# A change to a kernel

A Trainium2 kernel in Tile. Each change is traced through the code before it is run; then its result is given, and at the end why.

## The inputs

From the reference program:

~~~python
D_MODEL = 1024
BATCH = 1
SEQ = 1024
DEPTH = 2
CTX_LEN = 256
GRID_W = 64
MIX_WIDTH = D_MODEL
ATTN_HEADS = 4
ATTN_QK_DIM = 64
ATTN_V_DIM = 2 * ATTN_QK_DIM
Q_W = ATTN_HEADS * 2 * ATTN_QK_DIM
ATTN_WIDTH = ATTN_HEADS * ATTN_V_DIM
CONV_WIDTH = MIX_WIDTH - ATTN_WIDTH
CONV_GROUPS = 8
CONV_K = 3
K_OFF = Q_W
V_OFF = 2 * Q_W
B_OFF = V_OFF + ATTN_WIDTH
C_OFF = B_OFF + CONV_WIDTH
X_OFF = C_OFF + CONV_WIDTH
EVEN_IN = X_OFF + CONV_WIDTH
CHUNK = 128
CMLP_GROUPS = 4
CMLP_WIDTH = MIX_WIDTH
N_EXPERTS = 16
EXPERT_HIDDEN = D_MODEL
CAPACITY_FACTOR = 2
ROPE_THETA = 10000.0
NORM_EPS = 1e-6
Q_BLOCK = 128
N_EVEN = (DEPTH + 1) // 2
N_ODD = DEPTH // 2
kernel_name = "hybrid_diffattn_shortconv_chunkmlp_ecmoe_dit"
_first_inputs = setup_inputs
~~~

## The kernel

This version passes the check below. Parts that the changes do not touch are left out, as marked.

~~~python
from contextlib import ExitStack
import concourse.bass as bass
import concourse.tile as tile
from concourse import mybir
F32 = mybir.dt.float32
F32R = mybir.dt.float32r
BF = mybir.dt.bfloat16
I32 = mybir.dt.int32
AF = mybir.ActivationFunctionType
OP = mybir.AluOpType
AX = mybir.AxisListType
PSUM = bass.MemoryType.PSUM
DRAM = bass.MemoryType.DRAM
P = 128
D = 1024
KC = 8
SEQ = 1024
NT = 8
CTX = 256
NCT = 2
HEADS = 4
NE = 16
CAP = 128
EPS = 1e-6
ARENA = 52 * 1024 - 64
SHAPES = {
    "sizes": (D, SEQ, CTX),
}
class Buf:
    def __init__(self, arena, off, words, ap):
        self.arena, self.off, self.words, self.ap = arena, off, words, ap
    def free(self):
        self.arena.release(self.off, self.words)
    def alias(self, shape, dt):
        return self.arena.view(self.off, shape, dt)
    def __getitem__(self, k):
        return self.ap[k]
class Arena:
    def __init__(self, nc, ctx, words):
        self.nc = nc
        self.base = (nc.sbuf_base + 63) // 64 * 64
        ctx.enter_context(nc.sbuf_tensor("arena", [P, words], F32))
        self.count = 0
        self.segs = [[0, words, 0]]
        self.clock = 0
        self.zone = {}
    def _find(self, words, lo, hi, at=False):
        grid = min(words & -words, 1024)
        best = None
        segs = [[max(s, lo), min(s + n, hi), t] for s, n, t in self.segs if s < hi and s + n > lo]
        for i, (first, last, _) in enumerate(segs):
            for start in range(lo if at else (first + grid - 1) // grid * grid, last, grid):
                stamp, end = 0, start
                for s, e, t in segs[i:]:
                    if (s != end and end != start) or end - start >= words:
                        break
                    stamp, end = max(stamp, t), e
                if end - start >= words and (best is None or (stamp, start) < best):
                    best = (stamp, start)
        return best
    @staticmethod
    def words(shape, dt):
        n = 1
        for s in shape:
            n *= s
        return n, ((n if dt != BF else (n + 1) // 2) + 15) // 16 * 16
    def room(self, shape, zone):
        return self._find(self.words(shape, F32)[1], *self.zone[zone]) is not None
    def alloc(self, shape, dt=F32, zone="work", at=None):
        n, words = self.words(shape, dt)
        if zone == "work" and words <= 64:
            zone = "tiny"
        if at is not None:
            best = self._find(words, at, at + words, True)
        else:
            best = self._find(words, *self.zone[zone])
        if best is None:
            raise RuntimeError(f"no room for {words} in {zone} {at} {self.zone.get(zone)}: {self.segs}")
        off = best[1]
        self._take(off, words)
        ap = self.view(off, shape, dt)
        return Buf(self, off, words, ap)
    def view(self, off, shape, dt):
        n, _ = self.words(shape, dt)
        self.count += 1
        t = self.nc.alloc_sbuf_tensor_at(f"buf{self.count}", [P, n], dt, offset=self.base + 4 * off)
        ap = t.ap()
        names = "abcd"[:len(shape)]
        if len(shape) > 1:
            ap = ap.rearrange(f"p ({' '.join(names)}) -> p {' '.join(names)}", **dict(zip(names, shape)))
        return ap
    def _take(self, off, words):
        out = []
        for s, n, t in self.segs:
            e = s + n
            if e <= off or s >= off + words:
                out.append([s, n, t])
                continue
            if s < off:
                out.append([s, off - s, t])
            if e > off + words:
                out.append([off + words, e - off - words, t])
        self.segs = out
    def release(self, off, words):
        self.clock += 1
        self.segs.append([off, words, self.clock])
        self.segs.sort()
class Net:
    def __init__(self, tc, ctx, a, out, manual=False):
# ... lines 110 to 112 left out
        ps = ctx.enter_context(tc.tile_pool(name="ps", bufs=1, space=PSUM))
        dr = ctx.enter_context(tc.tile_pool(name="dr", bufs=1, space=DRAM))
        self.A = Arena(self.nc, ctx, ARENA)
        self.PS = ps.tile([P, 8, 512], F32, name="psum")
        self.X = dr.tile([SEQ, D], F32, name="xbuf")
        self.H2 = dr.tile([SEQ, D], F32, name="h2buf")
        self.QD = dr.tile([NT, P, HEADS, 3, P], F32, name="qbuf")
        self.MD = dr.tile([NT, P, KC, 2, P], F32, name="mixbuf")
        self.MR = dr.tile([2, 4, D], F32, name="modrows")
        self.dbg = {}
    def bank(self, b, n=1):
        return self.PS[:, b:b + n, :].rearrange("p a b -> p (a b)")
    def split(self, hi, lo, src):
        self.nc.scalar.copy(hi, src)
        self.nc.vector.tensor_tensor(out=lo, in0=src, in1=hi.bitcast(F32), op=OP.subtract)
    def bcast_load(self, dst, src_row, n):
        self.nc.sync.dma_start(dst, bass.AP(tensor=src_row.tensor, offset=src_row.offset,
                                            ap=[[0, P], [1, n]]))
    def rsqrt(self, dst, ss, scale, n):
        nc, A = self.nc, self.A
        w = A.alloc([3, n])
        v, i, t = w[:, 0], w[:, 1], w[:, 2]
        nc.vector.tensor_scalar(v, ss, scale, EPS, op0=OP.mult, op1=OP.add)
        nc.vector.tensor_scalar(i.bitcast(I32), v.bitcast(I32), 1, None, op0=OP.logical_shift_right)
        nc.vector.tensor_scalar(dst.bitcast(I32), i.bitcast(I32), -1.0, float(0x5F3759DF),
                                op0=OP.mult, op1=OP.add)
        for _ in range(3):
            nc.vector.tensor_tensor(out=t, in0=dst, in1=dst, op=OP.mult)
            nc.vector.scalar_tensor_tensor(t, t, -0.5, v, op0=OP.mult, op1=OP.mult)
            nc.vector.scalar_tensor_tensor(dst, t, 1.5, dst, op0=OP.add, op1=OP.mult)
        w.free()
    def constants(self):
        nc, A, a = self.nc, self.A, self.a
        self.ident = A.alloc([P], zone="const")
        ij = A.alloc([P])
        nc.gpsimd.iota(ij.ap.bitcast(I32), pattern=[[1, P]], base=0, channel_multiplier=-1)
        nc.vector.tensor_scalar(self.ident.ap, ij.ap.bitcast(I32), 0.0, None, op0=OP.is_equal)
        self.before = A.alloc([P], BF, zone="const")
        nc.vector.tensor_scalar(self.before.ap, ij.ap.bitcast(I32), 0.0, None, op0=OP.is_gt)
        ij.free()
        self.ones = A.alloc([P], BF, zone="const")
        nc.vector.memset(self.ones.ap, 1.0)
        self.onec = A.alloc([1], zone="const")
        nc.vector.memset(self.onec.ap, 1.0)
        self.iota = A.alloc([P], zone="const")
        nc.gpsimd.iota(self.iota.ap, pattern=[[1, P]], base=0, channel_multiplier=0,
                       allow_small_or_imprecise_dtypes=True)
        self.part = A.alloc([1], zone="const")
        nc.gpsimd.iota(self.part.ap, pattern=[[0, 1]], base=0, channel_multiplier=1,
                       allow_small_or_imprecise_dtypes=True)
        rows = A.alloc([P])
        nc.vector.memset(rows.ap, 0.0)
        def put(r, n, ap):
            nc.sync.dma_start(rows[r:r + n, :], ap)
        put(0, 8, a["c"].rearrange("o (k p) -> (o k) p", p=P))
        put(8, 8, a["c_ctx"].rearrange("(k p) -> k p", p=P))
        put(16, 16, a["norm1"].rearrange("l (k p) -> (l k) p", p=P))
        put(32, 12, a["even_conv_w"].rearrange("o i (k p) -> (o i k) p", p=P))
        put(44, 1, a["even_subln"])
        for l in range(2):
            put(48 + 16 * l, 16, a["b_mod"][l, 0:2 * D].rearrange("(k p) -> k p", p=P))
        pt = self.bank(7)[:, :P]
        nc.tensor.transpose(pt, rows.ap, self.ident.ap)
        self.cols = A.alloc([P], zone="const")
        nc.scalar.copy(self.cols.ap, pt)
        rows.free()
        self.sc = A.alloc([2, KC], zone="const")
        nc.scalar.activation(self.sc.ap, self.cols[:, 0:16].rearrange("p (s k) -> p s k", s=2), AF.Silu)
        self.subln = A.alloc([1], zone="const")
        nc.vector.tensor_scalar(self.subln.ap, self.cols[:, 44:45], 1.0 - 0.2, None, op0=OP.mult)
        lam = A.alloc([4, 64])
        self.bcast_load(lam.ap, a["even_lambda"], 256)
        pr = A.alloc([2, 64])
        v = lam.ap.rearrange("p (a b) n -> p a b n", a=2)
        nc.vector.tensor_tensor(out=pr.ap, in0=v[:, :, 0], in1=v[:, :, 1], op=OP.mult)
        s2 = A.alloc([2])
        nc.vector.tensor_reduce(out=s2.ap, in_=pr.ap, axis=AX.X, op=OP.add)
        e2 = A.alloc([2])
        nc.scalar.activation(e2.ap, s2.ap, AF.Exp)
        self.neglam = A.alloc([1], zone="const")
        nc.vector.tensor_tensor(out=self.neglam.ap, in0=e2[:, 1:2], in1=e2[:, 0:1], op=OP.subtract)
        nc.vector.tensor_scalar(self.neglam.ap, self.neglam.ap, -0.2, None, op0=OP.add)
        for b in (lam, pr, s2, e2):
            b.free()
    def first_mods(self):
        nc, A, a = self.nc, self.A, self.a
        pm = self.bank(6)[:, :32].rearrange("p (n s) -> p n s", s=2)
        tiles = []
        for b in range(8):
            w = A.alloc([KC, 256], zone="big")
            nc.sync.dma_start(w.ap, a["w_mod"][0].rearrange("(k p) n -> p k n", p=P)[:, :, b * 256:(b + 1) * 256])
            tiles.append(w)
        for b in range(8):
            for j in range(2):
                for k in range(KC):
                    nc.tensor.matmul(pm[:, 2 * b + j, :], tiles[b][:, k, j * P:(j + 1) * P], self.sc[:, :, k],
                                     start=(k == 0), stop=(k == KC - 1))
            tiles[b].free()
        m = A.alloc([16, 2])
        nc.vector.tensor_tensor(out=m.ap, in0=pm, in1=self.cols[:, 48:64, None].to_broadcast([P, 16, 2]), op=OP.add)
        self.shift, self.scale = {}, {}
        for s in range(2):
            sh, sc = A.alloc([KC], zone="const"), A.alloc([KC], zone="const")
            nc.vector.tensor_copy(sh.ap, m[:, 0:8, s])
            nc.vector.scalar_tensor_tensor(sc.ap, m[:, 8:16, s], 1.0, self.cols[:, 16:24], op0=OP.add, op1=OP.mult)
            self.shift[0, s], self.scale[0, s] = sh, sc
        m.free()
    def late_mods(self):
        nc, A, a = self.nc, self.A, self.a
        passes = ((0, 2 * D), (0, 4 * D), (1, 0), (1, 2 * D), (1, 4 * D))
        steps = [(l, c0, k, c) for l, c0 in passes for k in range(KC) for c in (0, D)]
        tiles, accs = {}, {}
        def fetch(i):
            if i >= len(steps):
                return
            l, c0, k, c = steps[i]
            w = A.alloc([D])
            nc.sync.dma_start(w.ap, a["w_mod"][l, k * P:(k + 1) * P, c0 + c:c0 + c + D])
            tiles[i] = w
        for i in range(2):
            fetch(i)
        for i, (l, c0, k, c) in enumerate(steps):
            if k == 0 and c == 0:
                acc = A.alloc([2 * D])
                nc.vector.memset(acc.ap, 0.0)
                nc.sync.dma_start(acc[0:1, :], a["b_mod"][l:l + 1, c0:c0 + 2 * D])
            fetch(i + 2)
            w = tiles.pop(i)
            nc.vector.scalar_tensor_tensor(acc[:, c:c + D], w.ap, self.sc[:, 0, k:k + 1], acc[:, c:c + D],
                                           op0=OP.mult, op1=OP.add)
            w.free()
            yield
            if k < KC - 1 or c == 0:
                continue
            if c0:
                for j in range(4):
                    pr = self.bank(7)[0:1, :]
                    nc.tensor.matmul(pr, self.onec.ap, acc[:, j * 512:(j + 1) * 512], start=True, stop=True)
                    row = A.alloc([512])
                    cols = slice((j % 2) * 512, (j % 2 + 1) * 512)
                    if c0 == 4 * D and j < 2:
                        g = A.alloc([512])
                        nc.sync.dma_start(g[0:1, :], a["norm2"][l:l + 1, cols])
                        nc.vector.scalar_tensor_tensor(row[0:1, :], pr, 1.0, g[0:1, :], op0=OP.add, op1=OP.mult)
                        g.free()
                    else:
                        nc.scalar.copy(row[0:1, :], pr)
                    nc.gpsimd.dma_start(self.MR[l:l + 1, (c0 - 2 * D) // D + j // 2, cols], row[0:1, :])
                    row.free()
                    yield
            else:
                pc = self.bank(7)[:, :16]
                for j in range(16):
                    nc.tensor.matmul(pc[:, j:j + 1], acc[:, j * P:(j + 1) * P], self.onec.ap, start=True, stop=True)
                sh, sc = self.shift[1, 0], self.scale[1, 0]
                nc.vector.tensor_copy(sh.ap, pc[:, 0:8])
                nc.vector.scalar_tensor_tensor(sc.ap, pc[:, 8:16], 1.0, self.cols[:, 24:32], op0=OP.add, op1=OP.mult)
                yield
            acc.free()
    def xn_tile(self, src, dst, banks):
        nc, A = self.nc, self.A
        x = A.alloc([D])
        nc.sync.dma_start(x.ap, src)
        sq = A.alloc([D])
        st = A.alloc([2])
        nc.scalar.activation(sq.ap, x.ap, AF.Square, accum_out=st[:, 0:1])
        self.rsqrt(st[:, 1:2], st[:, 0:1], 1.0 / D, 1)
        nc.vector.tensor_scalar(sq.ap, x.ap, st[:, 1:2], None, op0=OP.mult)
        pt = self.bank(banks, 2).rearrange("p (k n) -> p k n", k=KC)
        for k in range(KC):
            nc.tensor.transpose(pt[:, k, :], sq[:, k * P:(k + 1) * P], self.ident.ap)
        nc.scalar.copy(dst, pt)
        for b in (x, sq, st):
            b.free()
    def modulate(self, hi, lo, xn, scale, shift, n):
        nc, A = self.nc, self.A
        for k in range(KC):
            t = A.alloc([n])
            nc.scalar.activation(hi[:, k], xn[:, k], AF.Identity, bias=shift[:, k:k + 1], scale=scale[:, k:k + 1])
            nc.vector.tensor_scalar(t.ap, xn[:, k], scale[:, k:k + 1], shift[:, k:k + 1], op0=OP.mult, op1=OP.add)
            nc.vector.tensor_tensor(out=lo[:, k], in0=t.ap, in1=hi[:, k].bitcast(F32), op=OP.subtract)
            t.free()
    def conv_weights(self, cc):
        nc, A, a = self.nc, self.A, self.a
        w = {}
        for name, off in (("c", 2048), ("x", 2560), ("b", 1536)):
            raw = A.alloc([KC, P], zone="big")
            nc.sync.dma_start(raw.ap, a["even_w_in"][0].rearrange("(k p) n -> p k n", p=P)
                              [:, :, off + cc * P:off + (cc + 1) * P])
            hi, lo = A.alloc([KC, P], F32R, zone="big"), A.alloc([KC, P], F32R, zone="big")
            self.split(hi.ap, lo.ap, raw.ap)
            raw.free()
            w[name] = (hi, lo)
        return w
    def fmm(self, out, w, hT, n0, n):
        nc = self.nc
        (wh, wl), (hh, hl) = w, hT
        for k in range(KC):
            r = slice(n0, n0 + n)
            nc.tensor.matmul(out, wl[:, k, :], hh[:, k, r], start=(k == 0), stop=False)
            nc.tensor.matmul(out, wh[:, k, :], hl[:, k, r], start=False, stop=False)
            nc.tensor.matmul(out, wh[:, k, :], hh[:, k, r], start=False, stop=(k == KC - 1))
    def conv(self, cc, w, step):
        nc, A = self.nc, self.A
        bk = {"c": 0, "x": 2, "b": 4}
        for name in ("c", "x", "b"):
            for blk in range(2):
                self.fmm(self.bank(bk[name] + blk), w[name], self.hT, blk * 512, 512)
                step()
        gc = A.alloc([SEQ])
        nc.scalar.copy(gc.ap, self.bank(0, 2))
        u = A.alloc([SEQ])
        nc.vector.tensor_tensor(out=u.ap, in0=self.bank(2, 2), in1=gc.ap, op=OP.mult)
        y = gc
        cw = [self.cols[:, 32 + 4 * i + cc:33 + 4 * i + cc] for i in range(3)]
        nc.vector.tensor_scalar(y.ap, u.ap, cw[1], None, op0=OP.mult)
        nc.vector.scalar_tensor_tensor(y[:, 1:], u[:, :-1], cw[0], y[:, 1:], op0=OP.mult, op1=OP.add)
        nc.vector.scalar_tensor_tensor(y[:, :-1], u[:, 1:], cw[2], y[:, :-1], op0=OP.mult, op1=OP.add)
        nc.vector.tensor_tensor(out=y.ap, in0=self.bank(4, 2), in1=y.ap, op=OP.mult)
        m = A.alloc([2, SEQ], F32R)
        self.split(m[:, 0], m[:, 1], y.ap)
        for i in range(2):
            nc.gpsimd.dma_start(self.MD[:, :, HEADS + cc, i, :].rearrange("t p n -> p t n"),
                                m[:, i].bitcast(F32).rearrange("p (t n) -> p t n", t=NT))
        for b in (gc, u, m):
            b.free()
        for hi, lo in w.values():
            hi.free()
            lo.free()
    def head_weights(self, off, zone="big"):
        nc, A, a = self.nc, self.A, self.a
        raw = A.alloc([KC, P], zone=zone)
        nc.sync.dma_start(raw.ap, a["even_w_in"][0].rearrange("(k p) n -> p k n", p=P)[:, :, off:off + P])
        hi, lo = A.alloc([KC, P], F32R, zone=zone), A.alloc([KC, P], F32R, zone=zone)
        self.split(hi.ap, lo.ap, raw.ap)
        raw.free()
        return hi, lo
    def rope(self, dst, src, blk, scale):
        nc, A = self.nc, self.A
        r = slice(blk * 512, (blk + 1) * 512)
        kf = A.alloc([512])
        rot = A.alloc([512])
        nc.scalar.activation(kf.ap, src, AF.Copy, scale=scale)
        nc.vector.stream_shuffle(rot.ap, kf.ap, [(i + 16) % 32 for i in range(32)])
        nc.vector.tensor_tensor(out=rot.ap, in0=rot.ap, in1=self.sin[:, r], op=OP.mult)
        nc.vector.tensor_tensor(out=kf.ap, in0=kf.ap, in1=self.cos[:, r], op=OP.mult)
        nc.vector.tensor_tensor(out=dst, in0=kf.ap, in1=rot.ap, op=OP.add)
        kf.free()
        rot.free()
    def q_pass(self, h, w, step):
        nc, A = self.nc, self.A
        for blk in range(2):
            b = self.bank(2 * (h % 2) + blk)
            self.fmm(b, w, self.hT, blk * 512, 512)
            q = A.alloc([512])
            self.rope(q.ap, b, blk, 0.125)
            o = A.alloc([4, 3, P], F32R)
            q4 = q.ap.rearrange("p (t n) -> p t n", t=4)
            for m in range(2):
                s, d = slice(64 * m, 64 * m + 64), slice(64 - 64 * m, 128 - 64 * m)
                nc.scalar.copy(o[s, :, m, :], q4[s])
                nc.scalar.copy(o[d, :, m, :], q4[s])
                nc.vector.tensor_tensor(out=o[s, :, 2, :], in0=q4[s], in1=o[s, :, m, :].bitcast(F32), op=OP.subtract)
            nc.gpsimd.dma_start(self.QD[blk * 4:blk * 4 + 4, :, h].rearrange("t p i n -> p t i n"), o.ap.bitcast(F32))
            q.free()
            o.free()
            step()
        for x in w:
            x.free()
    def v_pass(self, w):
        nc = self.nc
        wh, wl = w
        for t in range(NT + NCT):
            hh, hl = self.hT if t < NT else self.cT
            r = slice((t % NT) * P, (t % NT + 1) * P)
            b = self.bank(4 + t % 2)
            for k in range(KC):
                nc.tensor.matmul(b, hl[:, k, r], wh[:, k, :], start=(k == 0), stop=False)
                nc.tensor.matmul(b, hh[:, k, r], wl[:, k, :], start=False, stop=False)
                nc.tensor.matmul(b, hh[:, k, r], wh[:, k, :], start=False, stop=(k == KC - 1))
            self.split(self.V[:, 0, t, :], self.V[:, 1, t, :], b)
    def k_pass(self, h, w):
        nc, A = self.nc, self.A
        kr = A.alloc([SEQ + CTX])
        for blk in range(2):
            b = self.bank(2 * (h % 2) + blk)
            self.fmm(b, w, self.hT, blk * 512, 512)
            self.rope(kr[:, blk * 512:(blk + 1) * 512], b, blk, 1.0)
        b = self.bank(4 + h % 2)[:, :CTX]
        self.fmm(b, w, self.cT, 0, CTX)
        nc.scalar.copy(kr[:, SEQ:], b)
        for m in range(2):
            s, d = slice(64 * m, 64 * m + 64), slice(64 - 64 * m, 128 - 64 * m)
            kt = self.kT[:, h, m, :]
            nc.scalar.copy(kt[s], kr[s, :])
            nc.vector.tensor_tensor(out=kt[d], in0=kr[s, :], in1=kt[s].bitcast(F32), op=OP.subtract)
        kr.free()
        for x in w:
            x.free()
    def layer0_mix(self):
        nc, A, a = self.nc, self.A, self.a
        A.zone["big"], A.zone["work"] = (20480, 38400), (38400, 49152)
        hh, hl = A.alloc([KC, SEQ], F32R, at=0), A.alloc([KC, SEQ], F32R, at=8192)
        ch, cl = A.alloc([KC, CTX], F32R, at=16384), A.alloc([KC, CTX], F32R, at=18432)
        self.cos, self.sin = A.alloc([SEQ], at=49152), A.alloc([SEQ], at=50176)
        self.hT, self.cT = (hh, hl), (ch, cl)
        xn_t, xn_c = hl.alias([KC, SEQ], F32), cl.alias([KC, CTX], F32)
        def xn(t):
            self.xn_tile(a["x"][0, t * P:(t + 1) * P, :], xn_t[:, :, t * P:(t + 1) * P], 2 * (t % 2))
        for t in range(4):
            xn(t)
        self.first_mods()
        w = self.conv_weights(0)
        for t in range(4, 8):
            xn(t)
        self.shift[1, 0], self.scale[1, 0] = A.alloc([KC], zone="const"), A.alloc([KC], zone="const")
        for b in range(2):
            r = slice(b * 512, (b + 1) * 512)
            self.modulate(hh[:, :, r], hl[:, :, r], xn_t[:, :, r], self.scale[0, 0], self.shift[0, 0], 512)
        nc.sync.dma_start(self.cos.ap, a["rope_cos"])
        nc.sync.dma_start(self.sin.ap, a["rope_sin"])
        mods = self.late_mods()
        def step(n):
            for _ in range(n):
                next(mods, None)
        for cc in range(4):
            wn = self.conv_weights(cc + 1) if cc < 3 else None
            self.conv(cc, w, lambda: step(3))
            w = wn
        self.V = A.alloc([2, NT + NCT, 512], F32R, at=20480)
        A.zone["big"] = (30720, 38400)
        qw = [self.head_weights(0)]
        for h in range(HEADS):
            if h < 3:
                qw.append(self.head_weights((h + 1) * P))
            self.q_pass(h, qw[h], lambda: step(3))
        for _ in mods:
            pass
        for t in range(NCT):
            self.xn_tile(a["ctx"][0, t * P:(t + 1) * P, :], xn_c[:, :, t * P:(t + 1) * P], 6)
        self.modulate(ch.ap, cl.ap, xn_c, self.scale[0, 1], self.shift[0, 1], CTX)
        A.zone["big"], A.zone["work"], A.zone["raw"] = (30720, 38912), (46080, 49152), (38912, 40960)
        vw = self.convert_block(*self.load_block(a["even_w_in"][0], 1024, 4))
        A.zone["big"] = (40960, 46080)
        kw = [self.head_weights(512)]
        self.v_pass(vw)
        for x in vw:
            x.free()
        self.kT = A.alloc([HEADS, 2, SEQ + CTX], F32R, at=30720)
        for h in range(HEADS):
            if h < 3:
                kw.append(self.head_weights(512 + (h + 1) * P))
            self.k_pass(h, kw[h])
        for b in (hh, hl, ch, cl, self.cos, self.sin):
            b.free()
    def load_block(self, src, c0, nraw, zone="raw"):
        kk = KC // nraw
        raws = []
        def load(i):
            raw = self.A.alloc([kk, 512], zone=zone)
            self.nc.sync.dma_start(raw.ap, src.rearrange("(k p) n -> p k n", p=P)[:, i * kk:(i + 1) * kk, c0:c0 + 512])
            raws.append(raw)
        return load, raws, nraw
    def convert_block(self, load, raws, nraw):
        A = self.A
        hi, lo = A.alloc([KC, 512], F32R, zone="big"), A.alloc([KC, 512], F32R, zone="big")
        kk = KC // nraw
        for i in range(nraw):
            while len(raws) <= i:
                load(len(raws))
            self.split(hi[:, i * kk:(i + 1) * kk], lo[:, i * kk:(i + 1) * kk], raws[i].ap)
            raws[i].free()
        return hi, lo
    def attention(self):
        nc, A, a = self.nc, self.A, self.a
        NK = SEQ + CTX
        A.zone["work"], A.zone["raw"] = (0, 20480), (40960, 49152)
        blocks = [self.load_block(a["w_out"][0], 512 * n, 2) for n in range(2)]
        for load, _, n in blocks:
            for i in range(n):
                load(i)
        KB = ((0, 512), (512, 512), (1024, 256))
        units = [(t, h) for t in range(NT) for h in range(HEADS)]
        qts, st, osb = {}, {}, {}
        def load_q(t):
            q = A.alloc([HEADS, 3, P], F32R)
            nc.sync.dma_start(q.ap.bitcast(F32), self.QD[t])
            qts[t] = q
        def scores(u):
# ... lines 502 to 510 left out
            for m in range(2):
                S = self.bank(3 * m, 3)
                s = slice(64 * m, 64 * m + 64)
                for c0, n in KB:
                    nc.tensor.matmul(S[:, c0:c0 + n], q[:, h, m, :], self.kT[:, h, m, c0:c0 + n],
                                     start=True, stop=False)
                    nc.tensor.matmul(S[:, c0:c0 + n], q[s, h, 2, :], self.kT[s, h, m, c0:c0 + n],
                                     start=False, stop=True)
            for m in range(2):
                S = self.bank(3 * m, 3)[:, :NK]
                nc.vector.tensor_reduce(out=sm[:, 0, m:m + 1], in_=S, axis=AX.X, op=OP.max, negate=True)
                nc.scalar.activation(p[:, m], S, AF.Exp, bias=sm[:, 0, m:m + 1], accum_out=sm[:, 1, m:m + 1])
            nc.vector.reciprocal(sm[:, 2, :], sm[:, 1, :])
            nc.vector.tensor_copy(st[t][:, 0, h:h + 1], sm[:, 2, 0:1])
            nc.vector.tensor_scalar(sm[:, 3, 0:1], sm[:, 1, 0:1], sm[:, 2, 1:2], self.neglam.ap,
                                    op0=OP.mult, op1=OP.mult)
            nc.vector.scalar_tensor_tensor(p[:, 0], p[:, 1], sm[:, 3, 0:1], p[:, 0], op0=OP.mult, op1=OP.add)
            sm.free()
            return p
        def values(u, p):
            t, h = units[u]
            aT = A.alloc([2, 10, P], F32R)
            for g, n in ((0, 4), (4, 4), (8, 2)):
                b = self.bank(6 + (g // 4) % 2).rearrange("p (j n) -> p j n", n=P)[:, :n, :]
                for j in range(n):
                    nc.tensor.transpose(b[:, j, :], p[:, 0, (g + j) * P:(g + j + 1) * P], self.ident.ap)
                self.split(aT[:, 0, g:g + n], aT[:, 1, g:g + n], b)
            p.free()
            o = self.bank(7)[:, :P]
            for j in range(10):
                r = slice(h * P, (h + 1) * P)
                nc.tensor.matmul(o, aT[:, 1, j], self.V[:, 0, j, r], start=(j == 0), stop=False)
                nc.tensor.matmul(o, aT[:, 0, j], self.V[:, 1, j, r], start=False, stop=False)
                nc.tensor.matmul(o, aT[:, 0, j], self.V[:, 0, j, r], start=False, stop=(j == 9))
            aT.free()
            nc.scalar.copy(osb[t][:, h, :], o)
            sq = A.alloc([P])
            nc.scalar.activation(sq.ap, o, AF.Square, accum_out=st[t][:, 1, h:h + 1])
            sq.free()
            if h == HEADS - 1:
                finish(t)
        def finish(t):
            s, o = st[t], osb[t]
# ... lines 554 to 560 left out
            for h in range(HEADS):
                nc.tensor.transpose(b[:, h, :], o[:, h, :], self.ident.ap)
            y = A.alloc([HEADS, P])
            nc.vector.tensor_scalar(y.ap, b, self.subln.ap, None, op0=OP.mult)
            m = A.alloc([HEADS, 2, P], F32R)
            self.split(m[:, :, 0, :], m[:, :, 1, :], y.ap)
            nc.gpsimd.dma_start(self.MD[t, :, 0:HEADS], m.ap.bitcast(F32))
            for x in (y, m, s, o, qts[t]):
# ... lines 569 to 583 left out
        nc, A, a = self.nc, self.A, self.a
# ... lines 585 to 591 left out
        def router(t, h2):
            pt = self.bank(4, 2).rearrange("p (k n) -> p k n", k=KC)
            for k in range(KC):
                nc.tensor.transpose(pt[:, k, :], h2[:, k * P:(k + 1) * P], self.ident.ap)
            hT = A.alloc([KC, P])
            nc.scalar.copy(hT.ap, pt)
            for k in range(KC):
                nc.tensor.matmul(pl[:, t, :], hT[:, k, :], wr[:, k, :], start=(k == 0), stop=(k == KC - 1))
            nc.scalar.copy(self.probs[:, t, :], pl[:, t, :])
            hT.free()
            h2.free()
# ... lines 603 to 640 left out
        nc, A = self.nc, self.A
# ... lines 642 to 661 left out
        nc, A = self.nc, self.A
# ... lines 663 to 687 left out
        sh = A.alloc([P])
# ... lines 689 to 706 left out
        acc = A.alloc([2, NT + 1, NE], BF)
# ... lines 708 to 710 left out
        pc = self.bank(7)[:, :256].rearrange("p (i n) -> p i n", i=2)
# ... lines 712 to 746 left out
        nc, A, a = self.nc, self.A, self.a
# ... lines 748 to 756 left out
        def pump():
            while stream and A.room([2, D], "ring"):
                e, m, i = stream.pop(0)
                raw = A.alloc([2, D], zone="ring")
                nc.sync.dma_start(raw.ap, a[m][l, e, i * 256:(i + 1) * 256, :].rearrange("(j p) n -> p j n", p=P))
                raws[e, m, i] = raw
        self.pump = pump
    def moe(self, l):
        nc, A, a = self.nc, self.A, self.a
# ... lines 766 to 768 left out
        G, XT, H = {}, {}, {}
# ... lines 770 to 788 left out
        def to_cols(src):
            hi, lo = A.alloc([KC, P], F32R), A.alloc([KC, P], F32R)
            for g in range(2):
                b = self.bank(6 + g).rearrange("p (j n) -> p j n", n=P)
                for j in range(4):
                    k = 4 * g + j
                    nc.tensor.transpose(b[:, j, :], src[:, k * P:(k + 1) * P], self.ident.ap)
                self.split(hi[:, 4 * g:4 * g + 4], lo[:, 4 * g:4 * g + 4], b)
            return hi, lo
# ... lines 798 to 816 left out
        def gate(e, mid=None):
            product(e, "w_gate", XT[e], 4, mid)
            s = A.alloc([D])
            nc.scalar.activation(s.ap, self.bank(4, 2), AF.Silu)
            H[e] = s
        def up(e, mid=None):
            product(e, "w_up", XT[e], 2, mid)
            s = H[e]
            nc.vector.scalar_tensor_tensor(s.ap, s.ap, G[e][1].ap, self.bank(2, 2), op0=OP.mult, op1=OP.mult)
            for b in XT.pop(e):
                b.free()
        def turn(e):
            s = H[e]
            H[e] = to_cols(s.ap)
            s.free()
        def down(e):
            product(e, "w_down", H[e], 0)
            for b in H.pop(e):
                b.free()
            xg, val, idx = G.pop(e)
            y = A.alloc([D])
            nc.vector.tensor_tensor(out=y.ap, in0=self.bank(0, 2), in1=g2.ap, op=OP.mult)
            nc.gpsimd.indirect_dma_start(out=self.X,
                                         out_offset=bass.IndirectOffsetOnAxis(ap=idx.ap.bitcast(I32)[:, :1], axis=0),
                                         in_=y.ap, in_offset=None, compute_op=OP.add)
            for b in (y, val, idx):
                b.free()
        def cols(e):
            XT[e] = to_cols(G[e][0].ap)
            G[e][0].free()
        def ahead(e):
            def f():
                if e < NE:
                    cols(e)
                if e + 1 < NE:
                    prep(e + 1)
            return f
# ... lines 854 to 859 left out
            def nxt(e=e):
                if e + 2 < NE:
                    prep(e + 2)
                if e + 1 < NE:
                    cols(e + 1)
# ... lines 865 to 872 left out
    def layer1_mix(self):
        nc, A, a = self.nc, self.A, self.a
        hh, hl = A.alloc([KC, SEQ], F32R, at=0), A.alloc([KC, SEQ], F32R, at=8192)
        A.zone["big"], A.zone["work"], A.zone["raw"] = (16384, 32768), (43008, 51200), (40960, 43008)
        def block(src, c0):
            return self.convert_block(*self.load_block(src, c0, 4))
        xn_t = hl.alias([KC, SEQ], F32)
# ... lines 880 to 887 left out
        vn = A.alloc([D])
# ... lines 889 to 893 left out
        wsT = A.alloc([2, 4, P], F32R)
# ... lines 895 to 898 left out
        bsT = A.alloc([4])
# ... lines 900 to 903 left out
        V = A.alloc([NT, D], at=32768)
        def tok(t, w, b):
            wh, wl = w
            r = slice(t * P, (t + 1) * P)
            for k in range(KC):
                nc.tensor.matmul(b, hl[:, k, r], wh[:, k, :], start=(k == 0), stop=False)
                nc.tensor.matmul(b, hh[:, k, r], wl[:, k, :], start=False, stop=False)
                nc.tensor.matmul(b, hh[:, k, r], wh[:, k, :], start=False, stop=(k == KC - 1))
        def spatial(t, vh, vl):
            o = self.bank(4, 2)
            for g in range(4):
                r = slice(g * 256, (g + 1) * 256)
                nc.tensor.matmul(o[:, r], wsT[:, 1, g], vh[:, r], start=True, stop=False)
                nc.tensor.matmul(o[:, r], wsT[:, 0, g], vl[:, r], start=False, stop=False)
                nc.tensor.matmul(o[:, r], wsT[:, 0, g], vh[:, r], start=False, stop=True)
                nc.scalar.activation(V[:, t, r], o[:, r], AF.Identity, bias=bsT[:, g:g + 1])
            vh.free()
            vl.free()
        n = 0
        prev = None
        for half in range(2):
            wn = block(win, D + 512) if half == 0 else block(win, 0)
            for t in range(NT):
# ... lines 927 to 931 left out
                if half == 1:
                    if prev is not None:
                        spatial(*prev)
                    sq, st = A.alloc([D]), A.alloc([2])
                    nc.scalar.activation(sq.ap, V[:, t], AF.Square, accum_out=st[:, 0:1])
                    self.rsqrt(st[:, 1:2], st[:, 0:1], 1.0 / D, 1)
                    nc.vector.scalar_tensor_tensor(sq.ap, V[:, t], st[:, 1:2], vn.ap, op0=OP.mult, op1=OP.mult)
                    vh, vl = A.alloc([D], F32R), A.alloc([D], F32R)
                    self.split(vh.ap, vl.ap, sq.ap)
                    sq.free()
                    st.free()
# ... lines 943 to 948 left out
        def turn(t):
            b = self.bank(4, 2).rearrange("p (k n) -> p k n", k=KC)
            for k in range(KC):
                nc.tensor.transpose(b[:, k, :], V[:, t, k * P:(k + 1) * P], self.ident.ap)
            r = slice(t * P, (t + 1) * P)
            self.split(hh[:, :, r], hl[:, :, r], b)
        prev2 = None
        for half in range(2):
            if half == 0:
                wn = block(win, 512)
                spatial(*prev)
            else:
                wo.append(block(a["w_out"][1], 0))
            for t in range(NT):
                b = self.bank(n % 4)
                n += 1
                tok(t, w, b)
                r = slice(half * 512, (half + 1) * 512)
                u = A.alloc([512])
                nc.scalar.activation(u.ap, b, AF.Gelu)
                nc.vector.tensor_tensor(out=V[:, t, r], in0=V[:, t, r], in1=u.ap, op=OP.mult)
                u.free()
                if half == 1:
                    if prev2 is not None:
                        turn(prev2)
                    prev2 = t
            for x in w:
                x.free()
            w = wn
        turn(prev2)
        V.free()
        wo.append(block(a["w_out"][1], 512))
        for x in (vn, wsT, bsT):
            x.free()
        return hh, hl, wo
    def final(self):
        nc, A, a = self.nc, self.A, self.a
        fn = A.alloc([D])
        self.bcast_load(fn.ap, a["final_norm"], D)
        for t in range(NT):
            x = A.alloc([D])
            nc.sync.dma_start(x.ap, self.X[t * P:(t + 1) * P, :])
            sq, st = A.alloc([D]), A.alloc([2])
            nc.scalar.activation(sq.ap, x.ap, AF.Square, accum_out=st[:, 0:1])
            self.rsqrt(st[:, 1:2], st[:, 0:1], 1.0 / D, 1)
            nc.vector.scalar_tensor_tensor(x.ap, x.ap, st[:, 1:2], fn.ap, op0=OP.mult, op1=OP.mult)
            nc.sync.dma_start(self.out[0, t * P:(t + 1) * P, :], x.ap)
            for b in (x, sq, st):
                b.free()
        fn.free()
    def run(self):
        nc, A, a = self.nc, self.A, self.a
        A.zone.update(const=(51200, 52736), tiny=(52736, ARENA), work=(38400, 49152))
        self.constants()
        self.layer0_mix()
        w = self.attention()
        def mix0(t):
            m = A.alloc([KC, 2, P], F32R)
            nc.sync.dma_start(m.ap.bitcast(F32), self.MD[t])
            return m[:, :, 0], m[:, :, 1], m.free
        self.start_stream(0)
        self.project(0, mix0, lambda t: a["x"][0, t * P:(t + 1) * P, :], w)
        self.route()
        A.zone["work"], A.zone["big"], A.zone["ring"] = (36864, 51200), (20480, 36864), (0, 20480)
        self.moe(0)
        hh, hl, w = self.layer1_mix()
        def mix1(t):
            r = slice(t * P, (t + 1) * P)
            return hh[:, :, r], hl[:, :, r], lambda: None
# ... lines 1018 to 1026 left out
_INS = ["x", "c", "ctx", "c_ctx", "w_mod", "b_mod", "norm1", "norm2", "even_w_in", "even_lambda", "even_subln",
        "even_conv_w", "odd_w_in", "odd_v_norm", "odd_w_s", "odd_b_s", "w_out", "w_router", "w_gate", "w_up",
        "w_down", "final_norm"]
def _rope_tables():
    import numpy as np
    inv = np.float32(1.0) / (np.float32(10000.0) ** (np.arange(0, 32, 2, dtype=np.float32) / np.float32(32)))
    pos = np.arange(SEQ)
    ang_r = (pos // 64).astype(np.float32)[:, None] * inv
    ang_c = (pos % 64).astype(np.float32)[:, None] * inv
    ang = np.concatenate([ang_r, ang_r, ang_c, ang_c], axis=-1)
    sign = np.where((np.arange(64) % 32) < 16, -1.0, 1.0).astype(np.float32)
    cos = np.cos(ang.astype(np.float64)).astype(np.float32)
    sin = np.sin(ang.astype(np.float64)).astype(np.float32) * sign
    two = lambda z: np.ascontiguousarray(np.concatenate([z, z], axis=1).T)
    return two(cos), two(sin)
def kernel(**inputs):
# ... lines 1043 to 1050 left out
    for name, v in arrays.items():
        args[name] = nc.dram_tensor(f"in_{name}_dram", v.shape, mybir.dt.from_np(v.dtype), kind="ExternalInput").ap()
        feed[f"in_{name}_dram"] = v
    out = nc.dram_tensor("out_0_dram", (1, SEQ, D), F32, kind="ExternalOutput").ap()
# ... lines 1055 to 1060 left out
~~~

## The check

Each version is built for the chip and then run in the instruction-level simulator with its race detector on. The run must end, and the outputs must be finite and agree with the reference within bounds. A version can fail by a data race, a semaphore race, a deadlock, NaN or inf, wrong values, a read of memory that it has not written, or a refusal by the build. The simulator fills memory that was never written with NaN and refuses most reads of bytes that still belong to an earlier tile. Tile gives a tile its slot at its first write; tiles of one tag take their slots in the order in which the code first writes them, while other ready work may be reordered; a deadlock over slots is found when the kernel is built.

## Change 1, to the kernel above

~~~diff
--- before.py
+++ after.py
@@ -44,7 +44,7 @@
         self.segs = [[0, words, 0]]
         self.clock = 0
         self.zone = {}
-    def _find(self, words, lo, hi, at=False):
+    def _find(self, words, lo, hi, at=False, pack=False):
         grid = min(words & -words, 1024)
         best = None
         segs = [[max(s, lo), min(s + n, hi), t] for s, n, t in self.segs if s < hi and s + n > lo]
@@ -55,8 +55,9 @@
                     if (s != end and end != start) or end - start >= words:
                         break
                     stamp, end = max(stamp, t), e
-                if end - start >= words and (best is None or (stamp, start) < best):
-                    best = (stamp, start)
+                key = (0 if pack else stamp, start)
+                if end - start >= words and (best is None or key < best):
+                    best = key
         return best
     @staticmethod
     def words(shape, dt):
@@ -66,14 +67,14 @@
         return n, ((n if dt != BF else (n + 1) // 2) + 15) // 16 * 16
     def room(self, shape, zone):
         return self._find(self.words(shape, F32)[1], *self.zone[zone]) is not None
-    def alloc(self, shape, dt=F32, zone="work", at=None):
+    def alloc(self, shape, dt=F32, zone="work", at=None, pack=False):
         n, words = self.words(shape, dt)
         if zone == "work" and words <= 64:
             zone = "tiny"
         if at is not None:
             best = self._find(words, at, at + words, True)
         else:
-            best = self._find(words, *self.zone[zone])
+            best = self._find(words, *self.zone[zone], pack=pack or zone in ("raw", "rows"))
         if best is None:
             raise RuntimeError(f"no room for {words} in {zone} {at} {self.zone.get(zone)}: {self.segs}")
         off = best[1]
@@ -130,16 +131,24 @@
                                             ap=[[0, P], [1, n]]))
     def rsqrt(self, dst, ss, scale, n):
         nc, A = self.nc, self.A
-        w = A.alloc([3, n])
-        v, i, t = w[:, 0], w[:, 1], w[:, 2]
-        nc.vector.tensor_scalar(v, ss, scale, EPS, op0=OP.mult, op1=OP.add)
+        if n == 1:
+            w = A.alloc([3])
+            v, i, t = w[:, 0:1], w[:, 1:2], w[:, 2:3]
+            nc.vector.tensor_scalar(v, ss, 0.5 * scale, 0.5 * EPS, op0=OP.mult, op1=OP.add)
+        else:
+            w = A.alloc([3, n])
+            v, i, t = w[:, 0], w[:, 1], w[:, 2]
+            nc.vector.tensor_scalar(v, ss, 0.5 * scale, 0.5 * EPS, op0=OP.mult, op1=OP.add)
         nc.vector.tensor_scalar(i.bitcast(I32), v.bitcast(I32), 1, None, op0=OP.logical_shift_right)
-        nc.vector.tensor_scalar(dst.bitcast(I32), i.bitcast(I32), -1.0, float(0x5F3759DF),
+        nc.vector.tensor_scalar(dst.bitcast(I32), i.bitcast(I32), -1.0, float(0x5F3759DF - 0x400000),
                                 op0=OP.mult, op1=OP.add)
         for _ in range(3):
-            nc.vector.tensor_tensor(out=t, in0=dst, in1=dst, op=OP.mult)
-            nc.vector.scalar_tensor_tensor(t, t, -0.5, v, op0=OP.mult, op1=OP.mult)
-            nc.vector.scalar_tensor_tensor(dst, t, 1.5, dst, op0=OP.add, op1=OP.mult)
+            if n == 1:
+                nc.vector.scalar_tensor_tensor(t, dst, v, dst, op0=OP.mult, op1=OP.mult)
+            else:
+                nc.vector.tensor_tensor(out=t, in0=dst, in1=dst, op=OP.mult)
+                nc.vector.tensor_tensor(out=t, in0=t, in1=v, op=OP.mult)
+            nc.vector.scalar_tensor_tensor(dst, t, 1.5, dst, op0=OP.subtract, op1=OP.mult, reverse0=True)
         w.free()
     def constants(self):
         nc, A, a = self.nc, self.A, self.a
@@ -196,30 +205,46 @@
             b.free()
     def first_mods(self):
         nc, A, a = self.nc, self.A, self.a
-        pm = self.bank(6)[:, :32].rearrange("p (n s) -> p n s", s=2)
-        tiles = []
-        for b in range(8):
-            w = A.alloc([KC, 256], zone="big")
-            nc.sync.dma_start(w.ap, a["w_mod"][0].rearrange("(k p) n -> p k n", p=P)[:, :, b * 256:(b + 1) * 256])
-            tiles.append(w)
-        for b in range(8):
-            for j in range(2):
-                for k in range(KC):
-                    nc.tensor.matmul(pm[:, 2 * b + j, :], tiles[b][:, k, j * P:(j + 1) * P], self.sc[:, :, k],
-                                     start=(k == 0), stop=(k == KC - 1))
-            tiles[b].free()
-        m = A.alloc([16, 2])
-        nc.vector.tensor_tensor(out=m.ap, in0=pm, in1=self.cols[:, 48:64, None].to_broadcast([P, 16, 2]), op=OP.add)
+        acc = A.alloc([2 * D])
+        rows = self.PS[0:1, 4:8, :]
+        for k in range(KC):
+            w = A.alloc([2 * D], zone="big")
+            nc.sync.dma_start(w.ap, a["w_mod"][0, k * P:(k + 1) * P, 0:2 * D])
+            if k == 0:
+                nc.vector.tensor_scalar(acc.ap, w.ap, self.sc[:, 0, k:k + 1], None, op0=OP.mult)
+            else:
+                nc.vector.scalar_tensor_tensor(acc.ap, w.ap, self.sc[:, 0, k:k + 1], acc.ap, op0=OP.mult, op1=OP.add)
+            for j in range(4):
+                nc.tensor.matmul(rows[:, j, :], self.sc[:, 1, k:k + 1], w[:, j * 512:(j + 1) * 512],
+                                 start=(k == 0), stop=(k == KC - 1))
+            w.free()
         self.shift, self.scale = {}, {}
-        for s in range(2):
-            sh, sc = A.alloc([KC], zone="const"), A.alloc([KC], zone="const")
-            nc.vector.tensor_copy(sh.ap, m[:, 0:8, s])
-            nc.vector.scalar_tensor_tensor(sc.ap, m[:, 8:16, s], 1.0, self.cols[:, 16:24], op0=OP.add, op1=OP.mult)
-            self.shift[0, s], self.scale[0, s] = sh, sc
+        self.feature_cols(0, 0, acc)
+        row = A.alloc([2 * D])
+        nc.scalar.copy(row[0:1, :], rows)
+        pc = self.bank(3)[:, :16]
+        for j in range(16):
+            nc.tensor.transpose(pc[:, j:j + 1], row[0:1, j * P:(j + 1) * P], self.ident[0:1, 0:1])
+        row.free()
+        self.finish_cols(0, 1, pc)
+    def feature_cols(self, l, s, acc, bank=2):
+        pc = self.bank(bank)[:, :16]
+        for j in range(16):
+            self.nc.tensor.matmul(pc[:, j:j + 1], acc[:, j * P:(j + 1) * P], self.onec.ap, start=True, stop=True)
+        acc.free()
+        self.finish_cols(l, s, pc)
+    def finish_cols(self, l, s, pc):
+        nc, A = self.nc, self.A
+        m = A.alloc([16])
+        nc.vector.tensor_tensor(out=m.ap, in0=pc, in1=self.cols[:, 48 + 16 * l:64 + 16 * l], op=OP.add)
+        sh, sc = A.alloc([KC], zone="const"), A.alloc([KC], zone="const")
+        nc.vector.tensor_copy(sh.ap, m[:, 0:8])
+        nc.vector.scalar_tensor_tensor(sc.ap, m[:, 8:16], 1.0, self.cols[:, 16 + 8 * l:24 + 8 * l],
+                                       op0=OP.add, op1=OP.mult)
+        self.shift[l, s], self.scale[l, s] = sh, sc
         m.free()
-    def late_mods(self):
-        nc, A, a = self.nc, self.A, self.a
-        passes = ((0, 2 * D), (0, 4 * D), (1, 0), (1, 2 * D), (1, 4 * D))
+    def late_mods(self, passes):
+        nc, A, a = self.nc, self.A, self.a
         steps = [(l, c0, k, c) for l, c0 in passes for k in range(KC) for c in (0, D)]
         tiles, accs = {}, {}
         def fetch(i):
@@ -234,12 +259,16 @@
         for i, (l, c0, k, c) in enumerate(steps):
             if k == 0 and c == 0:
                 acc = A.alloc([2 * D])
-                nc.vector.memset(acc.ap, 0.0)
-                nc.sync.dma_start(acc[0:1, :], a["b_mod"][l:l + 1, c0:c0 + 2 * D])
+                if c0:
+                    nc.vector.memset(acc.ap, 0.0)
+                    nc.sync.dma_start(acc[0:1, :], a["b_mod"][l:l + 1, c0:c0 + 2 * D])
             fetch(i + 2)
             w = tiles.pop(i)
-            nc.vector.scalar_tensor_tensor(acc[:, c:c + D], w.ap, self.sc[:, 0, k:k + 1], acc[:, c:c + D],
-                                           op0=OP.mult, op1=OP.add)
+            if c0 == 0 and k == 0:
+                nc.vector.tensor_scalar(acc[:, c:c + D], w.ap, self.sc[:, 0, k:k + 1], None, op0=OP.mult)
+            else:
+                nc.vector.scalar_tensor_tensor(acc[:, c:c + D], w.ap, self.sc[:, 0, k:k + 1], acc[:, c:c + D],
+                                               op0=OP.mult, op1=OP.add)
             w.free()
             yield
             if k < KC - 1 or c == 0:
@@ -260,15 +289,10 @@
                     nc.gpsimd.dma_start(self.MR[l:l + 1, (c0 - 2 * D) // D + j // 2, cols], row[0:1, :])
                     row.free()
                     yield
+                acc.free()
             else:
-                pc = self.bank(7)[:, :16]
-                for j in range(16):
-                    nc.tensor.matmul(pc[:, j:j + 1], acc[:, j * P:(j + 1) * P], self.onec.ap, start=True, stop=True)
-                sh, sc = self.shift[1, 0], self.scale[1, 0]
-                nc.vector.tensor_copy(sh.ap, pc[:, 0:8])
-                nc.vector.scalar_tensor_tensor(sc.ap, pc[:, 8:16], 1.0, self.cols[:, 24:32], op0=OP.add, op1=OP.mult)
+                self.feature_cols(l, 0, acc, 7)
                 yield
-            acc.free()
     def xn_tile(self, src, dst, banks):
         nc, A = self.nc, self.A
         x = A.alloc([D])
@@ -390,7 +414,7 @@
                 nc.tensor.matmul(b, hl[:, k, r], wh[:, k, :], start=(k == 0), stop=False)
                 nc.tensor.matmul(b, hh[:, k, r], wl[:, k, :], start=False, stop=False)
                 nc.tensor.matmul(b, hh[:, k, r], wh[:, k, :], start=False, stop=(k == KC - 1))
-            self.split(self.V[:, 0, t, :], self.V[:, 1, t, :], b)
+            nc.scalar.copy(self.V[:, t, :], b)
     def k_pass(self, h, w):
         nc, A = self.nc, self.A
         kr = A.alloc([SEQ + CTX])
@@ -418,34 +442,33 @@
         self.hT, self.cT = (hh, hl), (ch, cl)
         xn_t, xn_c = hl.alias([KC, SEQ], F32), cl.alias([KC, CTX], F32)
         def xn(t):
-            self.xn_tile(a["x"][0, t * P:(t + 1) * P, :], xn_t[:, :, t * P:(t + 1) * P], 2 * (t % 2))
+            self.xn_tile(a["x"][0, t * P:(t + 1) * P, :], xn_t[:, :, t * P:(t + 1) * P], 0)
+        self.first_mods()
         for t in range(4):
             xn(t)
-        self.first_mods()
         w = self.conv_weights(0)
         for t in range(4, 8):
             xn(t)
-        self.shift[1, 0], self.scale[1, 0] = A.alloc([KC], zone="const"), A.alloc([KC], zone="const")
         for b in range(2):
             r = slice(b * 512, (b + 1) * 512)
             self.modulate(hh[:, :, r], hl[:, :, r], xn_t[:, :, r], self.scale[0, 0], self.shift[0, 0], 512)
         nc.sync.dma_start(self.cos.ap, a["rope_cos"])
         nc.sync.dma_start(self.sin.ap, a["rope_sin"])
-        mods = self.late_mods()
+        mods = self.late_mods(((0, 2 * D), (0, 4 * D), (1, 0)))
         def step(n):
             for _ in range(n):
                 next(mods, None)
         for cc in range(4):
             wn = self.conv_weights(cc + 1) if cc < 3 else None
-            self.conv(cc, w, lambda: step(3))
+            self.conv(cc, w, lambda: step(2))
             w = wn
-        self.V = A.alloc([2, NT + NCT, 512], F32R, at=20480)
+        self.V = A.alloc([NT + NCT, 512], at=20480)
         A.zone["big"] = (30720, 38400)
         qw = [self.head_weights(0)]
         for h in range(HEADS):
             if h < 3:
                 qw.append(self.head_weights((h + 1) * P))
-            self.q_pass(h, qw[h], lambda: step(3))
+            self.q_pass(h, qw[h], lambda: step(1))
         for _ in mods:
             pass
         for t in range(NCT):
@@ -475,7 +498,7 @@
         return load, raws, nraw
     def convert_block(self, load, raws, nraw):
         A = self.A
-        hi, lo = A.alloc([KC, 512], F32R, zone="big"), A.alloc([KC, 512], F32R, zone="big")
+        hi, lo = (A.alloc([KC, 512], F32R, zone="big", pack=True) for _ in range(2))
         kk = KC // nraw
         for i in range(nraw):
             while len(raws) <= i:
@@ -529,19 +552,17 @@
             return p
         def values(u, p):
             t, h = units[u]
-            aT = A.alloc([2, 10, P], F32R)
+            aT = A.alloc([10, P])
             for g, n in ((0, 4), (4, 4), (8, 2)):
                 b = self.bank(6 + (g // 4) % 2).rearrange("p (j n) -> p j n", n=P)[:, :n, :]
                 for j in range(n):
                     nc.tensor.transpose(b[:, j, :], p[:, 0, (g + j) * P:(g + j + 1) * P], self.ident.ap)
-                self.split(aT[:, 0, g:g + n], aT[:, 1, g:g + n], b)
+                nc.scalar.copy(aT[:, g:g + n], b)
             p.free()
             o = self.bank(7)[:, :P]
             for j in range(10):
                 r = slice(h * P, (h + 1) * P)
-                nc.tensor.matmul(o, aT[:, 1, j], self.V[:, 0, j, r], start=(j == 0), stop=False)
-                nc.tensor.matmul(o, aT[:, 0, j], self.V[:, 1, j, r], start=False, stop=False)
-                nc.tensor.matmul(o, aT[:, 0, j], self.V[:, 0, j, r], start=False, stop=(j == 9))
+                nc.tensor.matmul(o, aT[:, j], self.V[:, j, r], start=(j == 0), stop=(j == 9))
             aT.free()
             nc.scalar.copy(osb[t][:, h, :], o)
             sq = A.alloc([P])
@@ -957,6 +978,9 @@
             if half == 0:
                 wn = block(win, 512)
                 spatial(*prev)
+                for x in (vn, wsT, bsT):
+                    x.free()
+                mods = self.late_mods(((1, 2 * D), (1, 4 * D)))
             else:
                 wo.append(block(a["w_out"][1], 0))
             for t in range(NT):
@@ -968,6 +992,8 @@
                 nc.scalar.activation(u.ap, b, AF.Gelu)
                 nc.vector.tensor_tensor(out=V[:, t, r], in0=V[:, t, r], in1=u.ap, op=OP.mult)
                 u.free()
+                for _ in range(3):
+                    next(mods, None)
                 if half == 1:
                     if prev2 is not None:
                         turn(prev2)
@@ -978,8 +1004,6 @@
         turn(prev2)
         V.free()
         wo.append(block(a["w_out"][1], 512))
-        for x in (vn, wsT, bsT):
-            x.free()
         return hh, hl, wo
     def final(self):
         nc, A, a = self.nc, self.A, self.a
~~~

### Trace

1. Hunks in order.
- `_find`/`alloc`: a `pack` flag picks the lowest free start; it is on for zones "raw" and "rows".
- `rsqrt`: `v` is halved, the magic constant is lowered by 0x400000, and the Newton step is rewritten with `reverse0=True`.
- `first_mods`: `acc` [2048] in "work", `w` [2048] in "big", `rows` in PSUM partition 0 banks 4-7; new `feature_cols` (bank 2 or 7) and `finish_cols`; transposes into bank 3.
- `late_mods(passes)`: no bias seed when `c0 == 0`; `acc.free()` moves.
- `v_pass`, `values`: `self.V` and `aT` become single F32 buffers, with one matmul per j.
- `layer0_mix`: `xn` always uses banks 0-1, `first_mods` runs first, three passes, `step(2)` and `step(1)`.
- `convert_block`: `pack=True`.
- `layer1_mix`: `vn, wsT, bsT` are freed earlier; a new generator for passes (1, 2048) and (1, 4096) is advanced 3 times per tile.

2. `rsqrt` arithmetic. `v` = (ss·scale + EPS)/2 = x/2. Halving lowers the float bits by 0x800000, so the shifted bits fall by 0x400000. The expression (magic − 0x400000) − (i − 0x400000) gives the old seed. For n == 1, `t = (dst·v)·dst` = y²x/2. With `reverse0` read as scalar minus tensor, `dst = (1.5 − t)·dst`, which is the Newton step. The Trainium skill does not say whether `scalar_tensor_tensor` accepts that keyword, so this stays open as a build risk.

3. `first_mods` values. `self.cols[:, k]` holds c[k·128+p], so `sc[:, 0, k]` scales row k·128+p of `w_mod`. `acc` is first written by `tensor_scalar` at k = 0 and accumulated for k = 1..7. The ones-matmul in `feature_cols` sums over partitions into `pc[:, j]`. Each has `start=True, stop=True`, so cleared bits in bank 2 harm no data. For s = 1, each j owns one bank (4+j) with `start=(k == 0)`: one group per bank, 512 columns. The bias comes from `cols[:, 48+16l : 64+16l]`, filled by `put(48 + 16 * l, 16, ...)` for l = 0, 1, and norm1 from `16+8l`. Both match the old slices 48:64, 16:24 and 24:32. `nc.scalar.copy(row[0:1, :], rows)` pairs a [1, 2048] output with a [1, 4, 512] input: equal counts, different rank, as in `nc.scalar.copy(gc.ap, ...)` only after a flatten. Whether the builder accepts this is not visible. The transposes read only partition 0 of `row`, which that copy writes.

4. Space in `layer0_mix`. "work" is 38400..49152, 10752 words. In `first_mods`, `acc` and `row` take 2048 words each, one after the other. In `conv`, the peak is `gc` 1024 + `u` 1024 + `m` 2048, beside the generator's `acc` 2048 and two `w` tiles of 1024: 8192 words, the same live set as before the change. `self.V` shrinks to 5120 words at 20480.

5. Does the first generator finish? Pass (0, 2048) yields 16 + 4 = 20, pass (0, 4096) 20, pass (1, 0) 16 + 1 = 17, for 57 in all. `conv` calls `step` 6 times × 2 × 4 chunks = 48, and `q_pass` 2 × 1 × 4 = 8, for 56. The line `for _ in mods: pass` takes the last yield, which runs `feature_cols(1, 0, acc, 7)` and sets `shift[1, 0]`, `scale[1, 0]`. Closed by that drain loop. Bank 7 is not used by `conv` (banks 0-5) or `q_pass` (banks 0-3).

6. Does the second generator finish? Passes (1, 2048) and (1, 4096) need 20 + 20 = 40 yields. The loop runs 2 halves × 8 tiles × 3 = 48 calls of `next`. Calls 1-16 accumulate, 17-20 write `MR[1, 0]` and `MR[1, 1]`, 21-36 accumulate, 37-40 write `MR[1, 2]` and `MR[1, 3]`. Call 41 (half 1, t = 5) frees `acc` and ends the generator. All four rows are written under the name `self.MR` before `layer1_mix` returns. Their readers lie in `project` and `moe`, which are left out. By the printed order, `self.moe(0)` precedes `layer1_mix` and takes `l = 0`. A read of `MR[1]` earlier in `layer1_mix` is not printed.

7. Space in `layer1_mix` "work": 43008..51200, 8192 words = 32768 bytes per partition. At creation, `spatial(*prev)` has freed `vh`, `vl`, and `vn`, `wsT`, `bsT` are freed after their last use there. The generator's peak is `acc` 2048 plus three `w` tiles at `fetch(i + 2)`, 5120 words = 20480 bytes. `u` is freed before the `next` calls. Grid 1024 gives eight slots. The hard case is i = 16: two `w` tiles are live and `acc` needs two adjacent slots. The old `acc` was just freed, which leaves such a pair, since `row` and `g` are freed each trip. Allocations in the left-out lines 880-903 are not counted. On the printed lines it fits. Bank 7 is free there: `tok` uses `n % 4`, `turn` and `spatial` use banks 4-5.

8. `pack` in "big" (16384..32768, 16384 words): a block is 2 × 4096 words, and two blocks are live at once. Grid 1024 with lowest-start placement keeps them at multiples of 4096: 16384, 20480, 24576, 28672. `wo.append(block(...))` in half 1 follows the free of the half 0 block. The last block follows the free of `w`. It fits exactly. In `layer0_mix`, "big" 30720..38912 holds 8192 words for `vw`, as before.

9. `pack` in "raw". In layer 0 the zone is 2048 words and each raw is [2, 512] = 1024 words. `convert_block` loads raw i, splits it and frees it, so every load now lands at 38912, under a new tensor name each time. Is load i+1 ordered after the ScalarE and VectorE reads of raw i? The arena reuses freed bytes under new names throughout, for example `w` in `late_mods`, so ordering must already follow addresses: with two slots, load 2 reused slot 0 before the change. Packing shortens the distance but keeps the same kind of overlap. In `attention`, four raws of 2048 words fill 40960..49152 either way.

10. `V` and `aT`. `nc.scalar.copy(self.V[:, t, :], b)` writes t = 0..9 from PSUM. `aT[:, g:g+n]` is written for 0-3, 4-7 and 8-9. Both matmul operands are F32, as in `router`. `o` in bank 7 overwrites the g = 4 transposes after their copy, a same-tensor dependency that Tile tracks. The Trainium skill, "PSUM — Partial Sum Buffer", warns that two engines on one bank collide; all banks belong to the single tile `self.PS`, where same-bank pairs are serialized. Plain fp32 products keep precision.

11. Weighing. No fault that is certain follows from the printed lines. The possible ones, in the order met, are build refusals: `reverse0`, the rank mismatch in step 3, the single-partition transpose, and the space in step 7. The riskiest new access is the late write of `MR[1]`, closed by the 48 calls of `next(mods, None)` against 40 yields. The forecast is a pass, with a build refusal as the main alternative.

Verdict before the run: it passes the check (chance of passing: 57 in 100).

### Result

The version passed the check.

## Why change 1 passed

A near version produced NaN or inf:

~~~text
NonfiniteError: modrows_65 has 131072 nan elements, 100%
~~~

From that version to this one:

~~~diff
--- before.py
+++ after.py
@@ -979,4 +979,7 @@
                 wn = block(win, 512)
                 spatial(*prev)
+                for x in (vn, wsT, bsT):
+                    x.free()
+                mods = self.late_mods(((1, 2 * D), (1, 4 * D)))
             else:
                 wo.append(block(a["w_out"][1], 0))
@@ -990,4 +993,6 @@
                 nc.vector.tensor_tensor(out=V[:, t, r], in0=V[:, t, r], in1=u.ap, op=OP.mult)
                 u.free()
+                for _ in range(3):
+                    next(mods, None)
                 if half == 1:
                     if prev2 is not None:
@@ -1000,6 +1005,4 @@
         V.free()
         wo.append(block(a["w_out"][1], 512))
-        for x in (vn, wsT, bsT):
-            x.free()
         return hh, hl, wo
     def final(self):
~~~

The weak place is `self.MR` (`name="modrows"`). The change cuts the generator in `layer0_mix` to `((0, 2 * D), (0, 4 * D), (1, 0))`, so nothing there writes `MR[1]` any more. Its only printed writer is the `nc.gpsimd.dma_start(self.MR[l:l + 1, ...` in `late_mods`.

The deciding rule comes from the code: a generator emits instructions only when it is advanced. `mods = self.late_mods(((1, 2 * D), (1, 4 * D)))` supplies the two dropped passes, each with 16 + 4 yields, 40 in all. `for _ in range(3): next(mods, None)` runs 2 × 8 × 3 = 48 times. Calls 17-20 write rows 0 and 1, and calls 37-40 write rows 2 and 3, before `layer1_mix` returns.

The near version lacks both lines, so `MR[1]` keeps the simulator's NaN fill. The message names `modrows_65` with 131072 elements, all NaN. The buffer holds only 2 × 4 × 1024 = 8192 elements, while 128 × 1024 = 131072, so this is likely one row of `MR[1]` read with a broadcast over the partitions, as `bcast_load` does. The reading line is left out and the message does not name the row. On a chip that read would return unwritten DRAM (not run).

The trace in hindsight. Step 6 decided it: 40 yields against 48 calls, recounted and confirmed, as are 57 yields against 56 calls plus the drain loop in step 5. Step 10 is too broad where it says that same-bank pairs are serialized: Tile does this for pairs of two different engines, while two TensorE accesses to one bank get queue order only. Step 6 rested on left-out lines for the readers of `MR[1]`, step 7 on uncounted allocations, step 9 on a guess that ordering follows addresses across tensor names, and step 10 on the dtype of `wr`, which is not printed. The pass settles, for the build and the simulator only, `reverse0`, the copy of `rows` across ranks, the single-partition transpose, the space in "work" and the packed reuse of "raw". The chip is not run.

To carry over. When passes of a generator that fills a DRAM buffer are moved to a later phase, list which pass writes each row, and check that the calls of `next` there reach the number of yields before the phase that reads those rows.
